# A change to a kernel

A Trainium2 kernel in Tile. Each change is traced through the code before it is run; then its result is given, and at the end why.

## The inputs

From the reference program:

~~~python
D_MODEL = 1024
BATCH = 1
SEQ = 512
DEPTH = 1
N_META = 16
CHUNK = 128
PAD = CHUNK - N_META
RET_HEADS = 4
RET_DK = D_MODEL // RET_HEADS
RET_DV = 2 * RET_DK
SB_HEADS = D_MODEL // 64
SB_DH = 64
D_FF = -(-8 * D_MODEL // (3 * 256)) * 256
ROPE_BASE = 10000.0
NORM_EPS = 1e-6
GN_EPS = 1e-5
PROJ_SPLIT = (
    RET_HEADS * RET_DK,
    RET_HEADS * RET_DK,
    RET_HEADS * RET_DV,
    RET_HEADS * RET_DV,
    SB_HEADS * SB_DH,
    SB_HEADS * SB_DH,
    SB_HEADS * SB_DH,
    D_MODEL,
    D_MODEL,
)
PROJ_WIDTH = sum(PROJ_SPLIT)
HEAD_DIM = 64
MIX_WIDTH = D_MODEL
W_A = MIX_WIDTH // 2
W_B = MIX_WIDTH - W_A
N_HEADS_A = W_A // HEAD_DIM
N_HEADS_B = W_B // HEAD_DIM
CONV_A_WIDTH = 3
CONV_B_WIDTH = 31
IN_PROJ_WIDTH = 3 * W_A + 2 * W_B
D_FF_2 = ((8 * D_MODEL // 3 + 255) // 256) * 256
RMS_EPS = 1e-6
LN_EPS = 1e-5
_drawn_inputs = setup_inputs
def setup_inputs(seed=0):
    out = dict(first_inputs(seed))
    for name, value in second_inputs(seed + 1).items():
        if name != "x":
            out[name + "_2"] = value
    return out
def setup_inputs(seed=0):
    import zlib
    import numpy as np
    out = dict(_drawn_inputs(seed))
    spreads = {}
    factors = {'norm_mix_post': 2.669,
     'norm_ffn_pre': 2.716,
     'norm_ffn_post': 12.965,
     'conv_b_bias_2': 43.416,
     'ln_b_gain_2': 155.24,
     'ln_b_bias_2': 200.0,
     'pre_mix_norm_2': 4.566,
     'post_mix_norm_2': 15.38,
     'pre_ffn_norm_2': 3.675,
     'post_ffn_norm_2': 17.784,
     'meta_tokens_2': 2.678}
    for name, (base, spread) in spreads.items():
        noise = np.random.default_rng([zlib.crc32(name.encode()), seed]).standard_normal(out[name].shape)
        drawn = base * np.exp(spread * noise) if base else spread * noise
        out[name] = __import__('jax').numpy.asarray(drawn.astype(out[name].dtype))
    for name, factor in factors.items():
        out[name] = (out[name] * factor).astype(out[name].dtype)
    return out
~~~

## The kernel

This version passes the check below. Parts that the changes do not touch are left out, as marked.

~~~python
from contextlib import ExitStack
import numpy as np
import concourse.bass as bass
import concourse.tile as tile
from concourse import mybir
from concourse.masks import make_identity
F32 = mybir.dt.float32
F32R = mybir.dt.float32r
BF16 = mybir.dt.bfloat16
AF = mybir.ActivationFunctionType
ALU = mybir.AluOpType
PSUM = bass.MemoryType.PSUM
# ... lines 13 to 16 left out
H_R = 4
# ... lines 18 to 26 left out
def _blk(name, r0, nk, c0, ncol):
    return ("B", name, r0, nk, c0, ncol)
def _feat(name, c0):
    return _blk(name, 0, 8, c0, 128)
def make_plan():
    p = []
    for kk in range(2):
        p.append(_blk("w_in", 512 * kk, 4, SV, 256))
# ... lines 35 to 44 left out
    for h in range(H_R):
# ... lines 46 to 48 left out
        if h > 0:
            for mm in range(4):
                p.append(("R", "w_ret_out", 512 * (h - 1), mm))
        for base in (RV, RG):
            for b in range(2):
                for kk in range(2):
                    p.append(_blk("w_in", 512 * kk, 4, base + 512 * h + 256 * b, 256))
    for mm in range(4):
        p += [_feat("w_in", GA + 256 * mm), _feat("w_in", GA + 256 * mm + 128)]
        p.append(("R", "w_ret_out", 512 * (H_R - 1), mm))
    for k in range(8):
        p.append(_blk("w_out", 128 * k, 1, 0, 1024))
# ... lines 61 to 63 left out
    for hf in range(2):
        for kk in range(11):
            p.append(_blk("w_ffn_out", 256 * kk, 2, 512 * hf, 512))
# ... lines 67 to 73 left out
    for k in range(8):
        p.append(_blk("w_out_2", 128 * k, 1, 0, 1024))
# ... lines 76 to 78 left out
    for hf in range(2):
        for kk in range(11):
            p.append(_blk("w_down_2", 256 * kk, 2, 512 * hf, 512))
    return p
def pack_weights(inputs, plan):
    out = np.empty((len(plan), 128, 1024), np.float32)
    for i, s in enumerate(plan):
# ... lines 86 to 94 left out
def shape_constants():
    half = D // H_R // 2
# ... lines 97 to 99 left out
    log_g = np.log1p(-(2.0 ** (-5.0 - np.arange(H_R))))[:, None, None]
    s = np.arange(128)[None, :, None]
    t = np.arange(T)[None, None, :]
    scale = (D // H_R) ** -0.5
# ... lines 104 to 111 left out
        self.after, self.ring = after, ring
class Order:
    def __init__(self):
        self.now, self.n, self.tasks = 0.0, 0, []
        self.clock, self.ready, self.used = {}, {}, {}
        self.banks = {}
        self.waiting, self.readers, self.maker = [], {}, {}
    def op(self, engine, cost, outs, ins):
        t = max([self.clock.get(engine, 0.0)] + [
            self.ready.get(x.tensor.name, 0.0) + (210.0 if self.maker.get(x.tensor.name) == engine == "vec" else 130.0)
            for x in ins] + [u + 130.0 for x in ins for e, u in self.banks.get(x.tensor.name, {}).items() if e != engine]) + cost
# ... lines 123 to 127 left out
        for x in outs:
            self.maker[x.tensor.name] = engine
            self.ready[x.tensor.name] = t + (2200.0 if engine == "dma" else 0.0)
    def left(self, *tiles):
        return max(0.0, max(self.ready.get(x.tensor.name, 0.0) for x in tiles) + 100.0 - self.now)
# ... lines 133 to 171 left out
    def at(self, e):
        return max([e.after] + [self.ready.get(x.tensor.name, 0.0) + 130.0 for x in e.ins])
# ... lines 174 to 183 left out
    def dispatch(self):
# ... lines 185 to 189 left out
        for engine in ("act", "vec"):
            while True:
                free = max(self.clock.get(engine, 0.0), self.now)
# ... lines 193 to 207 left out
class Engine:
    def __init__(self, engine, order, name):
        self.engine, self.order, self.name = engine, order, name
    def cost(self, op, out, ins, kw):
# ... lines 212 to 216 left out
        if self.name == "act":
            extra = sum(100.0 for k in ("accum_out", "scale", "bias") if hasattr(kw.get(k), "tensor"))
# ... lines 219 to 236 left out
class Ring:
    def __init__(self, pool, order, bufs):
        self.pool, self.order, self.bufs, self.live = pool, order, bufs, []
    def tile(self, shape, dt, **kw):
        if len(self.live) == self.bufs:
            old = self.live.pop(0)
            self.order.force(self.order.readers.pop(old, []))
            self.order.now = max(self.order.now, self.order.used.get(old, 0.0) + 100.0)
# ... lines 245 to 247 left out
    def free(self):
        od, live = self.order, self.live
        return len(live) < self.bufs or (all(e.done for e in od.readers.get(live[0], []))
                                         and od.used.get(live[0], 0.0) + 100.0 <= od.now)
class Stream:
    def __init__(self, sync, act, vec, order, raw, pool_hi, pool_lo, src, plan, n_raws):
        self.sync, self.act, self.vec, self.order, self.raw, self.pools, self.src, self.plan = sync, act, vec, order, raw, (pool_hi, pool_lo), src, plan
        self.n_raws = n_raws
        self.n_raw = self.n_split = self.n_got = 0
        self.raws, self.parts, self.place = {}, {}, {}
    def load(self, upto):
        while self.n_raw < min(upto, len(self.plan)):
            t = self.raw.tile([128, 1024], F32, tag="wr", name="wr")
# ... lines 261 to 263 left out
    def split(self, upto, wait=True):
        while self.n_split < min(upto, len(self.plan)):
# ... lines 266 to 268 left out
            pools = self.place.get(n, self.pools)
            hi = pools[0].tile([128, 1024], F32R, tag="wh", name="wh")
            lo = pools[1].tile([128, 1024], F32R, tag="wl", name="wl")
            slack = 5000.0 * (n - self.n_got + 1) - SLACK
# ... lines 273 to 283 left out
    def ahead(self, n):
        self.split(self.n_got + n, wait=False)
    def get(self, spec, ahead=2):
        assert self.plan[self.n_got] == spec, (self.plan[self.n_got], spec)
        self.split(self.n_got + 1)
        hi, lo, work = self.parts.pop(self.n_got)
        self.order.force(work)
        self.n_got += 1
        self.split(self.n_got + ahead, wait=False)
        return hi, lo
def body(tc, io, plan):
    nc = tc.nc
    with ExitStack() as ctx:
        pers = ctx.enter_context(tc.tile_pool(name="pers", bufs=1))
        rawp = ctx.enter_context(tc.tile_pool(name="rawp", bufs=3))
        whp = ctx.enter_context(tc.tile_pool(name="whp", bufs=4))
        wlp = ctx.enter_context(tc.tile_pool(name="wlp", bufs=4))
        gpool = ctx.enter_context(tc.tile_pool(name="gpool", bufs=2))
        stat = ctx.enter_context(tc.tile_pool(name="stat", bufs=8))
        ctx.enter_context(tc.manual_schedule())
# ... lines 304 to 306 left out
        ws = Stream(sync, act, vec, od, rawp, whp, wlp, io["w"], plan, 3)
# ... lines 308 to 312 left out
        def stall(*xs):
            for x in xs:
                if not x.tensor.name.startswith(PARTWISE):
                    od.now = max(od.now, od.ready.get(x.tensor.name, 0.0) + 100.0)
        def mm(out, a, b, start, stop):
# ... lines 318 to 320 left out
            od.ready[out.tensor.name] = od.now
# ... lines 322 to 325 left out
        def transpose(out, x):
# ... lines 327 to 330 left out
            od.ready[out.tensor.name] = od.now
# ... lines 332 to 340 left out
        def rstd_var(v, P=128):
# ... lines 342 to 344 left out
        def rstd(a, b, P=128):
# ... lines 346 to 353 left out
        def to_hT(hn, P, col0, pspool, tag, extra=None):
# ... lines 355 to 365 left out
        def pre_norm(x, P, g, col0, work, pspool, tag="t", extra=None, bufs=2):
# ... lines 367 to 379 left out
        def when_norm(x, P, g, col0, into, after=0.0):
# ... lines 381 to 410 left out
        def half(src, g, t, into, then):
# ... lines 412 to 415 left out
            def mult():
                vec.tensor_tensor(t, src, g, op=ALU.mult)
                then(s)
            od.when("act", STEP, (src,), square, (src, t), into)
        def finish(c, t, s, dst, then, into):
# ... lines 421 to 425 left out
            def add(i, r):
# ... lines 427 to 429 left out
                if not left[0]:
                    then(c, into)
# ... lines 432 to 438 left out
        def xfeat(spec, P, act=None, act0=NM):
            w = ws.get(spec)
            ps = P.tile([128, 512], F32, tag="mm", name="ps_x")
            featT(w, [(ps, act0, T)], act or hT)
            return ps
        def lfeat(spec, P, then=None):
            w = ws.get(spec)
            out = []
            for i in range(2):
                ps = P.tile([128, 512], F32, tag="mm", name="ps_l")[:, 0:HALF]
                featT(w, [(ps, HALF * i, HALF)], hT)
                if then:
                    then(i, ps)
# ... lines 452 to 462 left out
        def nat_block(base, emit_x, emit_m, P, amid=None, ahead=2):
            w = []
            for kk in range(2):
                c = ws.get(_blk("w_in", 512 * kk, 4, base, 256), ahead)
                w.append([x.rearrange("p (k c) -> p k c", c=256) for x in c])
            for c in range(4):
                ps = P.tile([128, 512], F32, tag="mm", name="ps_n")
# ... lines 470 to 476 left out
                ps = P.tile([128, 512], F32, tag="mm", name="ps_m")
# ... lines 478 to 491 left out
        mwork = mixer1.enter_context(tc.tile_pool(name="mwork", bufs=1))
        mst = mixer1.enter_context(tc.tile_pool(name="mstp", bufs=1)).tile([128, 8, 48], F32R, name="mst")
        front = ExitStack()
        F = front.enter_context(tc.tile_pool(name="F", bufs=1, side="right"))
# ... lines 496 to 499 left out
        ws.load(1)
        sync.dma_start(out=x0[1], in_=io["x"][128:256])
        ws.load(2)
# ... lines 503 to 507 left out
        ws.load(3)
# ... lines 509 to 520 left out
        def open_ysb():
            p = ysb_stack.enter_context(tc.tile_pool(name="ysbp", bufs=1, side="right"))
            ysb.extend([p.tile([128, 8, 512], F32R, name="ysb_hi"), p.tile([128, 8, 512], F32R, name="ysb_lo")])
            sgp.append(ysb_stack.enter_context(tc.tile_pool(name="sgp", bufs=5, side="right")))
# ... lines 525 to 528 left out
        with tc.tile_pool(name="S", bufs=2) as S, tc.tile_pool(name="SC", bufs=1) as SC, \
                tc.tile_pool(name="SZ", bufs=2, space=PSUM) as SZ, tc.tile_pool(name="SP", bufs=1, space=PSUM) as SP, \
                tc.tile_pool(name="SP2", bufs=3, space=PSUM) as SP2:
            PA, PR, PZ, P2 = Ring(SP, od, 1), Ring(SP, od, 2), Ring(SZ, od, 2), Ring(SP2, od, 3)
            def warm_up(n):
                ps = P2.tile([128, 512], F32, tag="mm", name="ps_w")
# ... lines 535 to 543 left out
            def norm_ahead(c):
# ... lines 545 to 547 left out
                if c in (1, 3):
                    ws.ahead((c + 1) // 2)
# ... lines 550 to 555 left out
            ws.split(1)
# ... lines 557 to 559 left out
            ws.split(2)
# ... lines 561 to 576 left out
                be = S.tile([128, L], F32, tag="be", name="be", bufs=4)
# ... lines 578 to 659 left out
            def stick(spacing):
                na, nb, part, started = 0, 0, 0, -1e9
                while st["heads"] < 16:
# ... lines 663 to 666 left out
                    elif nb in bes and od.ready[bes[nb].tensor.name] + 500.0 <= od.now and PR.free() and len(heads) < 2:
# ... lines 668 to 687 left out
                pv = P2.tile([128, 512], F32, tag="mm", name="ps_v")
# ... lines 689 to 694 left out
                pm = P2.tile([128, 512], F32, tag="mm", name="ps_v")
                transpose(pm[0:NM, 0:128], vT[:, 0:NM])
                stack(vm, 64, 32, pm[0:NM, 0:128])
            for p in range(8):
# ... lines 699 to 729 left out
                def ready(p, x, parts):
                    while not all_done(parts):
                        yield 150.0
                    yield od.left(*x[0], *x[1], x[2])
                    qkv[p] = x
                od.spawn(ready(p, (q, k, klo) + vs[p], parts))
                if 1 <= p < 7:
                    vT = S.tile([128, L], F32, tag="vT", name="vT", bufs=1)
                    lfeat(_feat("w_in", SV + 128 * (p + 1)), P2,
                          lambda i, ps: act.activation(vT[:, cs(HALF * i, HALF)], ps, AF.Copy))
                    turning = od.later(od.left(vT), lambda p=p, vT=vT: turn_v(p + 1, vT))
            for m in range(5):
                gate_b(m, P2)
            od.done(stick_task)
        macc = mixer1.enter_context(tc.tile_pool(name="macc", bufs=1))
        msb = macc.tile([128, 8, 512], F32, name="msb")
        with tc.tile_pool(name="BP", bufs=4, space=PSUM) as BP:
            for m in range(8):
                ps = xfeat(_feat("w_sb_out", 128 * m), BP, act=ysb, act0=0)
                vec.tensor_tensor(msb[:, m], sgb.pop(m), ps, op=ALU.mult)
                if m < 3:
                    gate_b(m + 5, BP)
        ysb_stack.close()
        macc2 = mixer1.enter_context(tc.tile_pool(name="macc2", bufs=1))
        ret = macc2.tile([128, 8, 512], F32, name="ret")
        yT = [macc2.tile([128, 4, 512], F32R, name=n) for n in ("yT_hi", "yT_lo")]
        sga = macc2.tile([128, 2, 512], F32, name="sga")
        rp, rs = ExitStack(), ExitStack()
        R2 = rp.enter_context(tc.tile_pool(name="R2", bufs=1, space=PSUM))
        RP = rp.enter_context(tc.tile_pool(name="RP", bufs=4, space=PSUM))
        R = rs.enter_context(tc.tile_pool(name="R", bufs=1))
        rot = R.tile([128, 2, L], F32, name="rot")
        sync.dma_start(out=rot, in_=io["rot"])
        cos, sin = rot[:, 0], rot[:, 1]
        rvm, sM = zeroed(R, [80, 512], 2)
        off = [0, 512, 896, 1152]
        def rotate(ps1, ps2, dst, c0, s0, n):
            ts = []
            for a, b in ((ps1, cos), (ps2, sin), (ps1, sin), (ps2, cos)):
                t = R.tile([128, 512], F32, tag="tA", name="rt", bufs=6)
                vec.tensor_tensor(t[:, 0:n], a, b[:, cs(c0, n)], op=ALU.mult)
                ts.append(t[:, 0:n])
            vec.tensor_tensor(ts[0], ts[0], ts[1], op=ALU.subtract)
            act.activation(dst[0][:, 0, cs(s0, n)], ts[0], AF.Copy)
            vec.tensor_tensor(ts[2], ts[2], ts[3], op=ALU.add)
            act.activation(dst[0][:, 1, cs(s0, n)], ts[2], AF.Copy)
            for d in range(2):
                vec.tensor_tensor(dst[1][:, d, cs(s0, n)], ts[2 * d], dst[0][:, d, cs(s0, n)].bitcast(F32),
                                        op=ALU.subtract)
        def scores(q, k, sT, dec, decm):
            for j in (0, 1, 2, 3, -1):
                t0, r = max(j, 0) * 128, (16 if j < 0 else 128)
                k0 = 0 if j < 0 else NM + 128 * j
                n = T - t0
                ps = R2.tile([128, 512], F32, tag="s", name="ps_s")
                for d in range(2):
                    mm3(ps[0:r, 0:n], pr(k, A, d, cs(k0, r)), pr(q, A, d, slice(t0, T)), d == 0, d == 1)
                tA = R.tile([128, 512], F32, tag="tA", name="ts", bufs=6)
                vec.tensor_tensor(tA[0:r, 0:n], ps[0:r, 0:n], (decm if j < 0 else dec)[0:r, 0:n], op=ALU.mult)
                if j < 0:
                    stack(sM, 32, 64, tA[0:16])
                else:
                    split(sT[0][:, cs(off[j], n)], sT[1][:, cs(off[j], n)], tA[:, 0:n])
                yield max(2500.0, od.left(ps))
        def outputs(sT, v, y):
            for i in range(4):
                ps = R2.tile([128, 512], F32, tag="y", name="ps_y", bufs=2)
                for j in range(i + 1):
                    mm3(ps, pr(sT, A, cs(off[j] + 128 * (i - j), 128)), pr(v, A, j, A), j == 0, False)
                mm(ps, sM[:, cs(128 * i, 128)], rvm, False, True)
                bn = small("bn", 6)
                vec.bn_stats(bn, ps)
                mv = small("mv", 2)
                vec.bn_aggr(mv, bn)
                r = rstd(mv[:, 1:2], None)
                yield od.left(r)
                vec.tensor_scalar(y[:, i], ps, mv[:, 0:1], r, op0=ALU.subtract, op1=ALU.mult)
                yield 300.0
        def turn(y):
            for c in range(4):
                ps = R2.tile([128, 512], F32, tag="t", name="ps_t")
                for e in range(4):
                    transpose(ps[:, cs(128 * e, 128)], y[:, c, cs(128 * e, 128)])
                split(yT[0][:, :, cs(128 * c, 128)], yT[1][:, :, cs(128 * c, 128)],
                      ps.rearrange("p (e t) -> p e t", e=4))
                yield max(1500.0, od.left(yT[1]))
        def ret_out(h, mm_, then, RP):
            w = [x.rearrange("p (m k c) -> p m k c", m=2, k=4) for x in ws.get(("R", "w_ret_out", 512 * h, mm_))]
            for m2 in range(2):
                ps = RP.tile([128, 512], F32, tag="mm", name="ps_r")
                for e in range(4):
                    od.tick()
                    mm3(ps, pr(w, A, m2, e, A), pr(yT, A, e, A), e == 0, e == 3)
                then(2 * mm_ + m2, ps)
        def ret_first(m, ps):
            act.activation(ret[:, m], ps, AF.Copy)
        def ret_add(m, ps):
            vec.tensor_tensor(ret[:, m], ret[:, m], ps, op=ALU.add)
        turned = None
        for h in range(H_R):
            dec = R.tile([128, T], F32, tag="dec", name="dec")
            sync.dma_start(out=dec, in_=io["dec"][h])
            decm = R.tile([16, T], F32, tag="decm", name="decm")
            sync.dma_start(out=decm, in_=io["decm"][h])
            q = [R.tile([128, 2, T], F32R, tag="qk", name="rq", bufs=4) for _ in range(2)]
            k = [R.tile([128, 2, L], F32R, tag="qk", name="rk", bufs=4) for _ in range(2)]
            ps1 = xfeat(_feat("w_in", RQ + 256 * h), RP)
            ps2 = xfeat(_feat("w_in", RQ + 256 * h + 128), RP)
            rotate(ps1, ps2, q, NM, 0, T)
            ps1 = lfeat(_feat("w_in", RK + 256 * h), RP)
            ps2 = lfeat(_feat("w_in", RK + 256 * h + 128), RP)
            for i in range(2):
                rotate(ps1[i], ps2[i], k, HALF * i, HALF * i, HALF)
            if h > 0:
                od.done(turned)
                for mm_ in range(4):
                    ret_out(h - 1, mm_, ret_add if h > 1 else ret_first, RP)
            v = [R.tile([128, 4, 512], F32R, tag=n, name=n) for n in ("rv_hi", "rv_lo")]
            sT = [R.tile([128, 1280], F32R, tag=n, name=n) for n in ("sT_hi", "sT_lo")]
            scored = od.spawn(scores(q, k, sT, dec, decm), od.left(k[1]))
            for b in range(2):
                bs = cs(256 * b, 256)
                nat_block(RV + 512 * h + 256 * b,
                          lambda c, ps: split(v[0][:, c, bs], v[1][:, c, bs], ps),
                          lambda m: stack(rvm[:, bs], 64, 32, m), RP)
            od.done(scored)
            y = R.tile([128, 4, 512], F32, tag="y", name="y")
            made = od.spawn(outputs(sT, v, y), od.left(sT[1], sM, v[1], rvm))
            gates = []
            def emit_g(c, ps):
                t = R.tile([128, 512], F32, tag="tA", name="tg", bufs=6)[:, 0:256]
                act.activation(t, ps, AF.Sigmoid)
                vec.tensor_tensor(t, t, ps, op=ALU.mult)
                def gate(bs=bs):
                    vec.tensor_tensor(y[:, c, bs], y[:, c, bs], t, op=ALU.mult)
                if made[3]:
                    gate()
                else:
                    gates.append(gate)
            for b in range(2):
                bs = cs(256 * b, 256)
                nat_block(RG + 512 * h + 256 * b, emit_g, None, RP)
                if b == 0:
                    od.done(made)
                    for f in gates:
                        f()
            turned = od.spawn(turn(y), od.left(y))
        def gate_a(m, pool):
            ps = xfeat(_feat("w_in", GA + 128 * m), pool)
            act.activation(sga[:, m % 2], ps, AF.Sigmoid)
        gate_a(0, RP)
        gate_a(1, RP)
        od.done(turned)
        rs.close()
        rp.close()
        P = Ring(ctx.enter_context(tc.tile_pool(name="P", bufs=6, space=PSUM)), od, 6)
        PT = Ring(ctx.enter_context(tc.tile_pool(name="PT", bufs=2, space=PSUM)), od, 2)
        resp = ctx.enter_context(tc.tile_pool(name="resp", bufs=1, side="right"))
# ... lines 888 to 893 stand in the diff
            sync.dma_start(out=h_res[:, c], in_=io["x"][128 * c:128 * c + 128])
        def ret_last(m, ps):
            t = ME.tile([128, 512], F32, tag="t", name="tm")
            vec.tensor_tensor(t, ret[:, m], ps, op=ALU.add)
            vec.tensor_tensor(t, t, sga[:, m % 2], op=ALU.mult)
            vec.tensor_tensor(t, t, msb[:, m], op=ALU.add)
            split(mT[0][:, m], mT[1][:, m], t)
        for mm_ in range(4):
            if mm_:
# ... lines 903 to 908 stand in the diff
        NP, NH = Ring(NW, od, 2), Ring(NW, od, 2)
        late, closers = [], []
        def settle():
            while late:
                od.finish(late.pop(0))
            while closers:
                closers.pop(0)()
        def run_tiles(tiles, first, between={}):
            def prep(n):
                spec, wide, post = tiles[n]
                w = ws.get(spec, min(2, 3 - n) if n < first else 2)
                if wide:
                    ps = [P.tile([128, 512], F32, tag="mm", name="ps")[:, 0:HALF] for _ in range(2)]
                    return w, ps, [(ps[0], 0, HALF), (ps[1], HALF, HALF)]
                ps = P.tile([128, 512], F32, tag="mm", name="ps")
                return w, ps, [(ps[:, 0:256], NM, 256), (ps[:, 256:512], NM + 256, 256)]
            while len(late) > 2:
                od.finish(late.pop(0))
            st = []
            for n in range(first):
                st.append(prep(n))
                featT(st[n][0], st[n][2][0:1], hT)
            settle()
            for n in range(first):
                featT(st[n][0], st[n][2][1:2], hT)
                tiles[n][2](st[n][1])
                ws.ahead(min(n + 1, 2))
            for n in range(first, len(tiles)):
                if n in between:
                    between[n]()
                w, ps, outs = prep(n)
                if not tiles[n][1]:
                    outs = [(ps, NM, T)]
                featT(w, outs, hT)
                tiles[n][2](ps)
        def norm_next(g):
            return lambda c, into: when_norm(h_res[:, c], 128, g, NM + 128 * c, into)
# ... lines 946 to 951 stand in the diff
                w, ps, pn, done = [], {}, {}, {}
                k1 = 4 if ready else 8
                def open_ps(c):
                    for hf in range(2):
                        ps[c, hf] = P.tile([128, 512], F32, tag="mm", name="ps_o")
                def step(c, hf, k):
                    od.tick()
                    mm3(ps[c, hf], pr(act, A, k, cs(128 * c, 128)), pr(w[k], A, cs(512 * hf, 512)), k == 0, k == 7)
                def close(c, hf):
                    if hf == 0:
                        pn[c] = NP.tile([128, 1024], F32, tag="pn", name="pn")
                        late.append([])
                    t, into = [pn[c][:, cs(512 * i, 512)] for i in range(2)], late[-1]
                    def both(s):
                        done.setdefault(c, []).append(s)
                        if len(done[c]) == 2:
                            finish(c, t, done[c], h_res[:, c], norm_next(gpre), into)
                    half(ps[c, hf], gpost[:, cs(512 * hf, 512)], t[hf], into, both)
                for c in range(first):
                    open_ps(c)
                for k in range(k1):
                    w.append(ws.get(_blk(name, 128 * k, 1, 0, 1024), 2))
                    if before:
                        before(k)
# ... lines 976 to 982 stand in the diff
                        if c == 2:
                            open_ps(3)
                            for k in range(k1):
                                step(3, 0, k), step(3, 1, k)
                    elif c >= first:
                        open_ps(c)
                    for hf in range(2):
                        for k in range(0 if c >= first and not ready else k1, 8):
# ... lines 991 to 997 stand in the diff
            gT = (gp.tile([128, FT, 512], F32R, name="gg_hi"), gp.tile([128, FT, 512], F32R, name="gg_lo"))
            fi = ExitStack()
            hold = {}
            def ftile():
                if "fi" not in hold:
                    hold["fi"] = Ring(fi.enter_context(tc.tile_pool(name="FI", bufs=4, side="right")), od, 4)
                return hold["fi"].tile([128, 512], F32, tag="ff", name="ff")
            def on_a(f):
                def post(ps):
                    sa = ftile()
                    act.activation(sa, ps, AF.Silu)
                    hold[f] = sa
                return post
            def on_b(f):
                def post(ps):
                    gt = ftile()
                    vec.tensor_tensor(gt, hold.pop(f), ps, op=ALU.mult)
                    act.activation(gT[0][:, f], gt, AF.Copy)
                    od.when("vec", 5000.0, (gT[0],), lambda: vec.tensor_tensor(
                        gT[1][:, f], gt, gT[0][:, f].bitcast(F32), op=ALU.subtract), (gt,), lows)
                return post
            tiles, lows = [], []
            for f in range(FT):
                tiles.append((names[0](f), False, on_a(f)))
                tiles.append((names[1](f), False, on_b(f)))
            run_tiles(tiles, 4)
            od.force(lows)
            gpost = load_g(gi_post)
            then = then()
            f0 = []
            for hf in range(2):
                ps = [P.tile([128, 512], F32, tag="mm", name="ps_o") for _ in range(4)]
                end = 11 - (tail if hf else 0)
                def step(c, kk, w):
                    for k2 in range(2):
                        od.tick()
                        k = 2 * kk + k2
                        mm3(ps[c], pr(gT, A, k, cs(128 * c, 128)), pr(w, A, cs(512 * k2, 512)), k == 0, k == 21)
                for kk in range(end):
                    w = ws.get(_blk(names[2], 256 * kk, 2, 512 * hf, 512), 2 if kk < end - 1 else 1)
                    for c in range(4):
                        step(c, kk, w)
                w = [ws.get(_blk(names[2], 256 * kk, 2, 512 * hf, 512), min(2, 3 - kk + end) if hf else 1) for kk in range(end, 11)]
                for c in range(4):
                    for kk in range(end, 11):
                        step(c, kk, w[kk - end])
                        if hf and c == 3:
                            ws.ahead(min(4 - tail + kk + 1 - end, 2))
                    if hf == 0:
                        f0.append([ftile()])
                        half(ps[c], gpost[:, 0:512], f0[c][0], None, f0[c].append)
                    else:
                        pn = NP.tile([128, 1024], F32, tag="pn", name="pn")[:, 0:512]
                        late.append([])
                        t, s0 = f0[c]
                        half(ps[c], gpost[:, 512:1024], pn, late[-1], lambda s, c=c, t=t, s0=s0, pn=pn, into=late[-1]: finish(
                            c, [t, pn], [s0, s], h_res[:, c], then, into))
            closers.append(fi.close)
            G.close()
        out_proj("w_out", mT, 1, 2, 2)
        mt_stack.close()
        def to_block2():
            g = load_g(4)
            xm = NP.tile([128, 1024], F32, tag="pn", name="xm")
            sync.dma_start(out=xm[:NM], in_=io["meta2"])
            late.append([])
            when_norm(xm[:NM], NM, g, 0, late[-1], od.now + 20000.0)
            return norm_next(g)
        ffn((lambda f: _feat("w_ffn_in", 128 * f), lambda f: _feat("w_ffn_in", 2816 + 128 * f), "w_ffn_out"), 3, to_block2)
        mixer2 = ExitStack()
        YP = mixer2.enter_context(tc.tile_pool(name="YP", bufs=1))
        Y = (YP.tile([128, 8, T], F32R, name="Y_hi"), YP.tile([128, 8, T], F32R, name="Y_lo"))
        M = mixer2.enter_context(tc.tile_pool(name="M", bufs=1))
        W = mixer2.enter_context(tc.tile_pool(name="MW", bufs=2))
        WZ = Ring(mixer2.enter_context(tc.tile_pool(name="WZ", bufs=3)), od, 3)
        lns = {}
        cp = M.tile([128, 4, 37], F32, name="cp")
        sync.dma_start(out=cp, in_=io["cp"])
        gpad = M.tile([128, 4, 14 + L], F32, name="gpad")
        pool.memset(gpad[:, :, 0:14], 0.0)
# ... lines 1078 to 1092 left out
        def conv_chain(i):
            js = [j for j in range(31) if j not in on_pe.get(i, ())]
# ... lines 1095 to 1101 left out
        def next_tap():
# ... lines 1103 to 1108 left out
            if not now and not conv["open"]:
                conv["part"] += 1
                for c in {2: (0, 1), 3: (2, 3)}.get(conv["part"], ()):
# ... lines 1112 to 1116 left out
        def diagonals():
            DG = dg.enter_context(tc.tile_pool(name="DG", bufs=1, side="right"))
# ... lines 1119 to 1132 left out
                ps = P.tile([128, 512], F32, tag="mm", name="ps_c")
# ... lines 1134 to 1140 left out
        def norm_b(c):
# ... lines 1142 to 1173 left out
            od.when("pe", STEP, (), first, (), into, od.ready[z.tensor.name] + 130.0, PT)
# ... lines 1175 to 1237 left out
        tiles = []
# ... lines 1239 to 1257 left out
def kernel(**inputs):
# ... lines 1259 to 1261 left out
    plan = make_plan()
    rot, dec, decm, mask = shape_constants()
    arrays = {
        "w": pack_weights(inputs, plan),
# ... lines 1266 to 1275 left out
    io = {k[3:]: nc.dram_tensor(k, a.shape, mybir.dt.from_np(a.dtype), kind="ExternalInput").ap() for k, a in arrays.items()}
    io["out"] = nc.dram_tensor("out_0_dram", (T, D), F32, kind="ExternalOutput").ap()
    with tile.TileContext(nc) as tc:
        body(tc, io, plan)
    r = run_bass_kernel_spmd(nc, [arrays], core_ids=[0])
    return r.results[0]["out_0_dram"].reshape(1, T, D)
~~~

## The check

Each version is built for the chip and then run in the instruction-level simulator with its race detector on. The run must end, and the outputs must be finite and agree with the reference within bounds. A version can fail by a data race, a semaphore race, a deadlock, NaN or inf, wrong values, a read of memory that it has not written, or a refusal by the build. The simulator fills memory that was never written with NaN and refuses most reads of bytes that still belong to an earlier tile. Tile gives a tile its slot at its first write; tiles of one tag take their slots in the order in which the code first writes them, while other ready work may be reordered; a deadlock over slots is found when the kernel is built.

## Change 1, to the kernel above

~~~diff
--- before.py
+++ after.py
@@ -888,6 +888,7 @@
         h_res = resp.tile([128, 4, 1024], F32, name="h_res")
         mt_stack, me_stack = ExitStack(), ExitStack()
         mtp = mt_stack.enter_context(tc.tile_pool(name="mtp", bufs=1, side="right"))
+        early = mt_stack.enter_context(tc.tile_pool(name="early", bufs=2, side="right"))
         ME = me_stack.enter_context(tc.tile_pool(name="ME", bufs=4))
         mT = [mtp.tile([128, 8, 512], F32R, name=n) for n in ("mT_hi", "mT_lo")]
         for c in range(4):
@@ -903,6 +904,11 @@
                 gate_a(2 * mm_, P)
                 gate_a(2 * mm_ + 1, P)
             ret_out(H_R - 1, mm_, ret_last, P)
+            if mm_ == 2:
+                for k in (3, 4):
+                    ws.place[plan.index(_blk("w_out", 128 * k, 1, 0, 1024))] = (early, early)
+            if mm_ == 3:
+                ws.ahead(5)
         me_stack.close()
         mixer1.close()
         NW = ctx.enter_context(tc.tile_pool(name="NW", bufs=2))
@@ -946,6 +952,7 @@
         def out_proj(name, act, gi_post, gi_pre, first, ready=None, before=None):
             gpost, gpre = load_g(gi_post), load_g(gi_pre)
             kept = 4 if ready else ws.n_split - ws.n_got
+            spare = 4 - sum(ws.n_got + k not in ws.place for k in range(kept))
             with tc.tile_pool(name="OW", bufs=8 - kept) as OW:
                 for k in range(kept, 8):
                     ws.place[ws.n_got + k] = (OW, OW)
@@ -976,7 +983,7 @@
                     for c in range(first):
                         step(c, 0, k), step(c, 1, k)
                 for k in range(k1, 8):
-                    w.append(ws.get(_blk(name, 128 * k, 1, 0, 1024), 4 - kept if k == 7 else 1))
+                    w.append(ws.get(_blk(name, 128 * k, 1, 0, 1024), spare if k == 7 else 1))
                 for c in range(4):
                     if ready:
                         ready(c)
@@ -991,7 +998,7 @@
                             step(c, hf, k)
                         close(c, hf)
                     if c == 2:
-                        ws.ahead(2 if ready else 4 - kept)
+                        ws.ahead(2 if ready else spare)
         def ffn(names, gi_post, then, tail=4):
             G = ExitStack()
             gp = G.enter_context(tc.tile_pool(name="G", bufs=1))
~~~

### Trace

1. Diff in order.
 - Hunk 1: new pool `early`, bufs=2, right side, on `mt_stack` after `mtp`.
 - Hunk 2: after `ret_out` at `mm_ == 2`, `w_out` blocks 3 and 4 are placed in `(early, early)`. At `mm_ == 3`, `ws.ahead(5)` is called.
 - Hunk 3: `spare` = 4 minus those kept blocks that are not in `ws.place`.
 - Hunks 4 and 5: `4 - kept` becomes `spare` in the `k == 7` get of the second loop and in the `c == 2` ahead.

2. Space for `early`. Tags `wh` and `wl`, two slots each of 1024*4 bytes: 16384 bytes per partition. With it, `h_res` 16384, `mtp` 32768 and `ME` 4*2048 = 8192 give 73728. The passing retention phase held, over the same left-side tiles, pool `R`: rot 4224, rvm and sM 4096, tA 12288, dec and decm 4096, qk 4*4224 = 16896, rv 16384, sT 10240, y 8192, which is 76416. `rs.close()` frees it first. The new total is below a total that fitted, so space closes.

3. Are the placements made in time? Call `w_out` block 0 index W. Each `mm` group in the plan is two `_feat` blocks and an "R" block, so W-3, W-2 and W-1 belong to `mm_ = 3`. After `ret_out` at `mm_ = 2`, `n_got` = W-3 and `self.split(self.n_got + ahead, wait=False)` reaches at most W-1 exclusive. Blocks W+3 and W+4 are unsplit, so `self.place.get(n, self.pools)` will find `early`. The name "w_out" differs from "w_out_2", so `plan.index` is unique. Closes.

4. Pool lifetime. `early` is opened after `mtp` and closes before it at `mt_stack.close()`, which follows `out_proj`; all eight blocks are got inside. Closes.

5. `ws.ahead(5)` at `n_got` = W. The get of W-1 already allowed W and W+1 to be split. The new call goes for W+2 (`whp`/`wlp`), W+3 and W+4 (`early`). W+2 is the fourth tile after W-2, whose readers (`gate_a(7)`) are already issued, so its slot comes free. If all go, kept = 5, and any gain at all gives kept of 3 or more.

6. `spare`: with kept = 3, 4 or 5, blocks 0, 1 and 2 are outside `place`, so `spare` = 1; with kept = 2 it is 2. `OW` has 8 - kept slots for exactly 8 - kept blocks. For kept = 5: W+5 to W+7 in three slots. Closes. For the second block's call with `ready`, kept = 4; unless some kept index is placed, `spare` = 0, as `4 - kept` was.

7. Is `spare` what limits the split-ahead in the first call? `out_proj("w_out", mT, 1, 2, 2)` leaves `ready` None, so `k1 = 4 if ready else 8` is 8. The edited loop `for k in range(k1, 8)` is empty. The eight gets run in the earlier loop, `ws.get(_blk(name, 128 * k, 1, 0, 1024), 2)`, which still has the constant 2. With kept = 5:
 - k = 0: limit W+3, nothing; k = 2: limit W+5, nothing.
 - k = 3: W+5 into `OW`; k = 5: W+7 into `OW`.
 - k = 6: n_got = W+7, limit W+9: W+8, unplaced, into `whp`/`wlp`.
 - k = 7: limit W+10: W+9 into `whp`/`wlp`.

8. Slots of `wh` (bufs=4) in write order: W-1, W, W+1, W+2, then W+8 takes that of W-1, then W+9 needs that of W. In the passing code kept = 2, so W, W+1, W+8 and W+9 fill four slots exactly, which matches 2 = 4 - kept. Now the demand is five.

9. When is W released? `first` = 2, so the k loop serves only c = 0 and 1. For c = 2 and 3, `range(0 if c >= first and not ready else k1, 8)` starts at 0, so `w[0]`, block W, is read again after the k = 7 get. If the split of W+9 is issued in this stretch, its first write waits for matmuls that come later.

10. Does that close a cycle? The split runs on the act/vec engines, whose instructions `tc.manual_schedule()` keeps in the order in which the kernel wrote them. PSUM ring `P` has six slots: c = 0 and 1 take four, c = 2 two, and c = 3 needs those of c = 0, freed by the act/vec work of `close`. Work queued behind the blocked split cannot run, so the c = 3 matmuls that read W cannot run either. PE waits for act/vec and act/vec wait for PE.

11. Could the split of W+9 be held until after c = 3? `ws.ahead(spare)` at c = 2 only asks for W+9 exclusive and holds nothing back. Dispatch lines are left out, but c = 2 and 3 last 32 `mm3` steps with `od.tick()` in each, and the raw slot for W+9 comes free at the split of W+6. Late dispatch or kept = 2 would escape; neither is shown.

12. Forecast: space, indices and lifetimes hold. The fault is the unchanged look-ahead of 2 at k = 6 and 7, which asks for a fifth tile in four slots while block W is still to be read. No stale data would result, since the slot is withheld until release. A slot deadlock, found at build, is the expected first failure.

Verdict before the run: it deadlocks (chance of passing: 17 in 100).

### Result

The version deadlocked.

~~~text
DeadlockException: Deadlock detected!
Tile wh_8750 (needed by I-8752, InstActivation from kernel.py::235) is waiting for a slot of tag 'wh' (without tag= or offset=, a tile's tag is its name) of pool 'whp' (bufs=4); all of that tag's slots are held by wh_8529, wh_8561, wh_8605, wh_8732.
Tile wr_8754 (needed by I-8755, InstDMACopy from kernel.py::235) is waiting for a slot of tag 'wr' (without tag= or offset=, a tile's tag is its name) of pool 'rawp' (bufs=3); all of that tag's slots are held by wr_8700, wr_8718, wr_8736.
Tile ps_o_8871 (needed by I-8873, InstMatmult from kernel.py::319) is waiting for a slot of tag 'mm' of pool 'P' (bufs=6); all of that tag's slots are held by ps_o_8626, ps_o_8627, ps_o_8628, ps_o_8629, ps_o_8774, ps_o_8775.
If the tiles on a line above must be live at the same time, raise bufs= for their tag or give some of them another tag.
  line 1285, in kernel: with tile.TileContext(nc) as tc:
~~~

## Trying a fix

Steps 7 to 10 found this fault. By creation order, wh_8529, wh_8561, wh_8605 and wh_8732 are likely blocks W, W+1, W+2 and W+8, and wh_8750 is W+9. The first get loop's constant 2 must respect `spare`; the wr and ps_o lines are likely consequences.

~~~diff
--- before.py
+++ after.py
@@ -978,5 +978,5 @@
                     open_ps(c)
                 for k in range(k1):
-                    w.append(ws.get(_blk(name, 128 * k, 1, 0, 1024), 2))
+                    w.append(ws.get(_blk(name, 128 * k, 1, 0, 1024), min(2, 7 - k + spare)))
                     if before:
                         before(k)
~~~

After get k, the split limit is at most W+8+`spare`. With `spare` = 1, k = 6 may split W+8 and k = 7 adds nothing, so `whp` holds four tiles. W+9 is split only in `run_tiles`, after every matmul on W is issued. With `spare` = 2, and in the `ready` call, the limits are unchanged. The remaining risks are left-out dispatch order and a fault over space or slots hidden behind this one; success is likely. Chance of passing: 87 in 100.

The patched version passed the check.

The run confirms that the whole check passes with `min(2, 7 - k + spare)`; the patched version was not run on a chip. The patch cures the fault for the check: W+9 is no longer asked for while block W still has matmuls to be issued. It gives up the split of W+9 inside `out_proj`, and keeps the early blocks. A fifth slot in `whp` and `wlp` would be another place to mend, if space allows.

## Why change 1 failed

The deciding rule is a count: blocks that stay live across a phase, plus blocks that the look-ahead may ask for before the last reads of those blocks are issued, must fit the pool's `bufs`, where those reads depend on work queued behind the split. Here they do: the blocked `InstActivation` stands ahead of the `close` work that frees ring `P` for c = 3, whose matmuls are the last to read W. The `ps_o` line of the message is thus a link of the cycle, not only a consequence of it. The rule comes from the code's slot counts and the message. The kernel before the change was protected because its look-ahead of 2 made `kept` at most 2, so W, W+1, W+8 and W+9 just filled the four slots.

On a chip. The build stops while the instructions are being ordered, so no program exists and nothing reaches a chip.

The trace in hindsight. The forecast of a slot deadlock was right. Step 8 decided it, once step 7 had found the constant 2 untouched in the loop that really runs; both hold. Steps 10 and 11 lean on left-out lines: the dispatch order. The result settles what matters of them: by the numbers in the names, three `wh` holders were made before the first `ps_o`, so at least one more block was kept early, and the split of W+9 was not held back until after c = 3. Step 6's word on the call with `ready` rests on a call that is not printed, though the patched version passes with it. `spare` is 1 whether `kept` was 3, 4 or 5.

To carry over. When a change keeps one more block of a rotating weight pool live across a phase, recount every look-ahead constant in that phase against the pool's `bufs`. Include those the diff leaves alone, and check which loop runs for the call in question.
